# A change to a kernel

A Trainium2 kernel in raw Bass. Each change is traced through the code before it is run; then its result is given, and at the end why.

## The inputs

From the reference program:

~~~python
D_MODEL = 1024
BATCH = 1
SEQ = 256
DEPTH = 1
CHUNK = 64
D_MIX = D_MODEL
GM_GROUPS = 8
GM_GROUP_DIM = 64
GM_WIDTH = GM_GROUPS * GM_GROUP_DIM
GM_BLOCK = 128
DN_HEADS = 4
DN_HEAD_DIM = 128
DN_WIDTH = DN_HEADS * DN_HEAD_DIM
DN_CONV = 4
D_IN = 2 * GM_WIDTH + 4 * DN_WIDTH + 2 * DN_HEADS
D_FF = 2816
EPS = 1e-6
MEM_LEN = 256
FFN_RES_WEIGHT = 0.5
CONV_A_WIDTH = D_MODEL
CONV_A_K = 3
SSM_D_INNER = 2 * D_MODEL
SSM_HEAD_DIM = 64
SSM_HEADS = SSM_D_INNER // SSM_HEAD_DIM
SSM_GROUPS = 4
SSM_STATE = 128
SSM_CONV_K = 4
SSM_CHUNK = 128
SSM_CONV_CH = SSM_D_INNER + 2 * SSM_GROUPS * SSM_STATE
XATTN_HEADS = 4
XATTN_HEAD_DIM = D_MODEL // XATTN_HEADS
XATTN_SCALE = 1.0 / math.sqrt(XATTN_HEAD_DIM)
IN_SIZES = (CONV_A_WIDTH, CONV_A_WIDTH, CONV_A_WIDTH,
            SSM_D_INNER, SSM_CONV_CH, SSM_HEADS,
            D_MODEL, D_MODEL)
D_IN_PROJ = sum(IN_SIZES)
IN_SPLITS = tuple(int(v) for v in np.cumsum(IN_SIZES)[:-1])
_drawn_inputs = setup_inputs
def setup_inputs(seed=0):
    out = dict(first_inputs(seed))
    for name, value in second_inputs(seed + 1).items():
        if name != "x":
            out[name + "_2"] = value
    return out
def setup_inputs(seed=0):
    import zlib
    import numpy as np
    out = dict(_drawn_inputs(seed))
    spreads = {}
    factors = {'gm_ln_g': 2.677,
     'gm_ln_b': 6.944,
     'ffn1_norm_2': 5.396,
     'mix_norm_2': 2.768,
     'ssm_conv_b_2': 4.702,
     'ssm_d_2': 64.0,
     'ssm_norm_2': 19.15,
     'xattn_norm_2': 8.0,
     'mem_norm_2': 8.0,
     'ffn2_norm_2': 21.521,
     'final_norm_2': 7.933}
    for name, (base, spread) in spreads.items():
        noise = np.random.default_rng([zlib.crc32(name.encode()), seed]).standard_normal(out[name].shape)
        drawn = base * np.exp(spread * noise) if base else spread * noise
        out[name] = __import__('jax').numpy.asarray(drawn.astype(out[name].dtype))
    for name, factor in factors.items():
        out[name] = (out[name] * factor).astype(out[name].dtype)
    return out
~~~

## The kernel

This version passes the check below. Parts that the changes do not touch are left out, as marked.

~~~python
from contextlib import ExitStack
import numpy as np
import concourse.bass as bass
from concourse import mybir
F32 = mybir.dt.float32
F32R = mybir.dt.float32r
BF16 = mybir.dt.bfloat16
ALU = mybir.AluOpType
ACT = mybir.ActivationFunctionType
P = 128
T = 256
NT = T // P
D = 1024
KD = D // P
DFF = 2816
KFF = DFF // P
CH = 256
NCH = DFF // CH
RING = 4
SLOT = 2048
EPS = 1e-6
GM_G, GM_C, GM_W = 8, 64, 512
H1, DH1 = 4, 128
TAPS1 = 4
CONV_A_K = 3
SSM_IN, SSM_HD, SSM_H, SSM_G, SSM_N = 2048, 64, 32, 4, 128
HPG = SSM_H // SSM_G
SSM_CONV_K = 4
XH, XDH, MEM = 4, 256, 256
SOLVE_LEVELS = [2 ** i for i in range(7)]
# ... lines 31 to 34 left out
    units, count = {}, [0]
    full = [(0, 1, 2, 3), (4, 5, 6, 7)]
    def add(name, granules=full):
        units[name] = Unit(name, granules, count[0])
# ... lines 39 to 42 left out
        for half in range(2):
# ... lines 44 to 56 left out
    for half in range(2):
# ... lines 58 to 77 left out
def build(nc, w, out, row_scratch):
    units = plan_stream()
# ... lines 80 to 83 left out
        at = place[0]
        place[0] += size + 31 & ~31
        return nc.alloc_sbuf_tensor_at(name, shape, dt, offset=at)
    ident = sb("ident", [P, P])
    up_to = sb("up_to", [P, P])
# ... lines 89 to 98 left out
    minus_half = sb("minus_half", [P, NT * H1])
# ... lines 100 to 131 left out
    def cell(name, n, shape, dt=F32, plus=0):
        return nc.alloc_sbuf_tensor_at(name, shape, dt, offset=scratch + n * CELL + plus)
# ... lines 134 to 141 left out
    work = nc.alloc_psum_tensor("work", [P, 4, 512], F32)
# ... lines 143 to 153 left out
    sq_done, squares = sem("sq_done"), sem("squares")
# ... lines 155 to 162 left out
    S = Signals(nc, ctx)
    block = ctx.enter_context(nc.Block())
    def wait(eng, s, value, it=None, per=0):
# ... lines 166 to 195 left out
    def split_hi(act, u, i, it=None):
        g = u.g + i
        wait(act, raw_ready[g % RING], 16 * (g // RING + 1), it, 16)
        if g >= RING:
            wait(act, gran_done, g - RING + 1, it, RING)
        act.activation(granule(whi, u, i), granule(raw, u, i), ACT.Copy).then_inc(hi_ready, 1)
    def split_lo(eng, u, i, it=None):
        g = u.g + i
        wait(eng, hi_ready, g + 1, it, RING)
        eng.tensor_tensor(granule(wlo, u, i), granule(raw, u, i), granule(whi, u, i).bitcast(F32),
                          ALU.subtract).then_inc(lo_odd if g % 2 else lo_even, 1)
# ... lines 207 to 246 left out
    def square(act, src, total):
        if squared[0]:
            act.wait_ge(squares, squared[0])
        act.activation(junk[:, 0:src.shape[-1]], src, ACT.Square, accum_out=total).then_inc(squares, 1)
        squared[0] += 1
# ... lines 252 to 344 left out
        for half in range(2):
# ... lines 346 to 356 left out
        bank = work[:, c % 2, :]
# ... lines 358 to 384 left out
        for half in range(2):
# ... lines 386 to 418 left out
        def step(c, it=None):
            silu(c - 1, it)
            split_hi(act, units[f"ffn{f}.up{c + 1}"], 0, it)
            round_hidden(c - 1, it)
            split_hi(act, units[f"ffn{f}.up{c + 1}"], 1, it)
# ... lines 424 to 463 left out
    def ffn_vector(dve, f, next_units):
        b = FFN_NORM[f]
        def product(c, it=None):
# ... lines 467 to 474 left out
        def rest_hidden(c, it=None):
# ... lines 476 to 478 left out
            flat = "p k t -> p (k t)"
            dve.tensor_tensor(hid_lo[:, at, :].rearrange(flat), work[:, c % 2, :],
                              hid_hi[:, at, :].rearrange(flat).bitcast(F32), ALU.subtract).then_inc(hidlo_done, 1)
        def step(c, it=None):
            product(c - 1, it)
            split_lo(dve, units[f"ffn{f}.up{c + 1}"], 0, it)
            rest_hidden(c - 1, it)
# ... lines 486 to 514 left out
        def step(c, it=None):
            split_lo(pool, units[f"ffn{f}.up{c + 1}"], 1, it)
# ... lines 517 to 523 left out
        for half in range(2):
# ... lines 525 to 529 left out
    S8 = NT * H1
    proj = cell("proj", 0, [P, 2, NT, 512])
    k_feat = cell("k_feat", 2, [P, H1, T])
    ya_hi = cell("ya_hi", 2, [P, 4, T], F32R)
# ... lines 534 to 540 stand in the diff
    v_beta = cell("v_beta", 7, [P, NT, 512])
    low = cell("low", 8, [P, S8, P])
    o1 = cell("o1", 8, [P, NT, 512])
    attnT = cell("attnT", 9, [P, S8, P])
    lowT = cell("lowT", 10, [P, S8, P])
    inv = cell("inv", 11, [P, S8, P])
    invT = cell("invT", 12, [P, S8, P])
    corr = cell("corr", 13, [P, S8, P])
    o_state = cell("o_state", 13, [P, 512])
    z_act = cell("z_act", 14, [P, NT, 512])
# ... lines 551 to 556 left out
    v_new = cell("v_new", 20, [P, NT, 512])
    yb_hi = cell("yb_hi", 21, [P, 4, T], F32R)
    yb_lo = cell("yb_lo", 22, [P, 4, T], F32R)
    m1_conv = sb_small["m1_conv"]
# ... lines 561 to 585 stand in the diff
    def once(name):
        return S[STEP[name][0] + "_steps"], STEP[name][1]
    def step(name):
        engine, n = STEP[name]
        steps_made[engine] += 1
        assert steps_made[engine] == n, f"{name} is out of order"
        return S[engine + "_steps"]
    dve_count = [0]
    def dlink(op):
        op.then_inc(S["dve_chain"], 1)
        dve_count[0] += 1
        return dve_count[0]
    def dwait(dve, n=None):
        dve.wait_ge(S["dve_chain"], dve_count[0] if n is None else n)
# ... lines 600 to 605 left out
    def plink(op):
        op.then_inc(pool_chain, 1)
        chained[0] += 1
    def pwait(pool):
        pool.wait_ge(pool_chain, chained[0])
    def flat(a):
        return a.rearrange("p a b -> p (a b)")
    def bank(n, k=1):
        return work[:, n, :] if k == 1 else work[:, n:n + k, :].rearrange("p a b -> p (a b)")
    def to_features(pe, src, n):
        for blk in range(4):
            for t in range(NT):
                tr = pe.transpose(work[:, n + blk // 2, (blk % 2) * T + t * P:(blk % 2) * T + (t + 1) * P],
                                  src[:, t, blk * P:(blk + 1) * P], ident[:, :])
        return tr
# ... lines 621 to 626 left out
    def feature_block(n, blk):
        return work[:, n + blk // 2, (blk % 2) * T:(blk % 2 + 1) * T]
    convs = {"act": 0, "dve": 0}
    def conv_first(act, n, dst, taps, weight):
        convs["act"] += 1
        for blk in range(4):
            act.activation(dst[:, blk, :], feature_block(n, blk), ACT.Copy,
                           scale=weight(blk, taps - 1)).then_inc(S["tap_ready"], 1)
    def conv(dve, n, dst, taps, weight):
        last = [0] * 4
        for s in range(1, taps):
            for blk in range(4):
                if s == 1 and blk % 2 == 0:
                    dve.wait_ge(S["tap_ready"], 4 * convs["dve"] + blk + 2)
                if s > 1:
                    dwait(dve, last[blk])
                last[blk] = dlink(dve.scalar_tensor_tensor(
# ... lines 644 to 649 stand in the diff
                load(sp, units["m1." + name], i, w["t_m1_in"][(3, 2, 4, 1, 0, 5)[j]])
        for name in ("out_a", "out_b"):
            for i in range(2):
                load(sp, units["m1." + name], i, w["t_m1_out"][i])
    def narrow(pe, hi, lo, n, dst):
        for t in range(NT):
            tok = slice(t * P, (t + 1) * P)
            for kt in range(KD):
                pe.matmul(dst(t), xT_hi[:, kt, tok], hi[:, kt, :], start=kt == 0, stop=False)
                pe.matmul(dst(t), xT_hi[:, kt, tok], lo[:, kt, :], start=False, stop=False)
                mm = pe.matmul(dst(t), xT_lo[:, kt, tok], hi[:, kt, :], start=False, stop=kt == KD - 1)
# ... lines 661 to 663 left out
    def per_head(pe, t, lhsT, rhs, n):
        for h in range(H1):
            mm = pe.matmul(work[:, n, h * P:(h + 1) * P], lhsT(h), rhs(h), start=True, stop=True)
        return mm
    def level_products(pe, level, part):
        for t in range(NT):
            n = H1 * t
# ... lines 671 to 676 stand in the diff
                pe.wait_ge(S["corr_ready"], NT * (level - 1) + t + 1)
                if level < LEVELS - 1:
                    mm = per_head(pe, t, lambda h: invT[:, n + h, :], lambda h: corr[:, n + h, :], 2 + t)
                    mm.then_inc(S["inv_product"], 1)
            elif level < LEVELS - 1:
                pe.wait_ge(S["inv_ready"], NT * level + t + 1)
# ... lines 683 to 685 left out
            else:
                mm = per_head(pe, t, lambda h: corr[:, n + h, :], lambda h: invT[:, n + h, :], 2 + t)
                mm.then_inc(S["invT_product"], 1)
    def level_updates(dve, level, part):
        mask = level_mask[:, level, :].rearrange("p (a b) -> p a b", a=1).broadcast_to([P, H1, P])
        for t in range(NT):
            n = slice(H1 * t, H1 * t + H1)
            product = work[:, 2 + t, :].rearrange("p (h b) -> p h b", h=H1)
            if part == 0:
                dve.wait_ge(S["corr_product"], NT * (level - 1) + t + 1)
                dve.tensor_tensor(corr[:, n, :], product, mask, ALU.mult).then_inc(S["corr_ready"], 1)
            elif part == 1 and level < LEVELS - 1:
                dve.wait_ge(S["inv_product"], NT * (level - 1) + t + 1)
                dve.tensor_tensor(inv[:, n, :], inv[:, n, :], product, ALU.subtract).then_inc(S["inv_ready"], 1)
            elif part == 2 and level < LEVELS - 1:
                dve.wait_ge(S["invT_product"], NT * (level - 1) + t + 1)
                dve.tensor_copy(invT[:, n, :], product).then_inc(S["invT_ready"], 1)
            elif part == 2:
# ... lines 704 to 710 stand in the diff
        def run(name, j, pre=None):
            if pre is not None:
# ... lines 713 to 719 left out
        def k_features():
            pe.wait_ge(S["proj_ready"], 2)
            to_features(pe, proj[:, 0, :, :], 0).then_inc(step("k_proj_t"), 1)
        def decay_sums():
            pe.wait_ge(params_loaded, 16 * len(PARAMS))
            pe.wait_ge(*once("log_g_ready"))
            pe.matmul(work[:, 3, 32:40], up_to[:, :], log_g, start=True, stop=True)
            pe.matmul(work[:, 3, 40:48], ones[:, :], log_g, start=True, stop=True).then_inc(step("g_sums"), 1)
        def k_tokens():
# ... lines 729 to 734 stand in the diff
            to_features(pe, proj[:, 1, :, :], 0).then_inc(step("q_proj_t"), 1)
        def decay_rows():
            pe.wait_ge(*once("row_ready"))
            pe.wait_ge(*once("k_conv_done"))
# ... lines 739 to 753 stand in the diff
            to_features(pe, proj[:, 0, :, :], 0).then_inc(step("v_proj_t"), 1)
        def low_transposed():
            pe.wait_ge(S["low_ready"], NT)
            for n in range(S8):
                tr = pe.transpose(work[:, 2 + n // H1, (n % H1) * P:(n % H1 + 1) * P], low[:, n, :], ident[:, :])
            tr.then_inc(step("lowT_t"), 1)
        def v_tokens():
            pe.wait_ge(*once("v_feat_ready"))
            to_tokens(pe, v_feat, 0).then_inc(step("v_tok_t"), 1)
        def scores():
# ... lines 764 to 770 stand in the diff
            to_tokens(pe, q_feat, 0).then_inc(step("q_tok_t"), 1)
        def gm_mix():
# ... lines 773 to 775 left out
            for t in range(NT):
                for g in range(GM_G):
                    c = slice(g * GM_C, (g + 1) * GM_C)
                    mm = pe.matmul(work[:, t, c], gm_wT[:, g, :], gm_v[:, t, c], start=True, stop=True)
            mm.then_inc(step("gm_mixed"), 1)
        def ya_features():
# ... lines 782 to 784 left out
        def chain1():
# ... lines 786 to 789 left out
            per_head(pe, 1, lambda h: k_beg[:, h * P:(h + 1) * P], lambda h: invT[:, H1 + h, :],
                     3).then_inc(step("wT_product"), 1)
        def chain2():
# ... lines 793 to 847 stand in the diff
        run("q", 1)
        run("v", 2, lambda: pe.wait_ge(S["acc_read"], 1))
        run("gv", 3, lambda: pe.wait_ge(S["acc_read"], 2))
        run("gu", 4, lambda: pe.wait_ge(S["acc_read"], 3))
        run("z", 5, lambda: pe.wait_ge(S["acc_read"], 4))
        ua, ub = units["m1.out_a"], units["m1.out_b"]
        pe.wait_ge(S["ya_split"], 2)
        pe.wait_ge(S["acc_read"], 5)
# ... lines 856 to 862 stand in the diff
    def m1_scalar(act):
        b = B_MIX1
        wt = lambda base: (lambda blk, tap: m1_conv[:, base + blk, tap:tap + 1])
        def evac(name, j, dst, func=ACT.Copy, signal=None):
            wait_unit_done(act, units["m1." + name])
            for t in range(NT):
                act.activation(dst[:, t, :], m1_banks(j)[t], func, scale=rstd[:, t:t + 1]).then_inc(signal, 1)
            act.wait_ge(signal, evac.counts.setdefault(id(signal), 0) + NT)
            evac.counts[id(signal)] += NT
            act.sem_inc(S["acc_read"], 1)
        evac.counts = {}
# ... lines 874 to 893 left out
        act.wait_ge(*once("a_biased"))
# ... lines 895 to 899 left out
        act.wait_ge(*once("k_proj_t"))
        conv_first(act, 0, k_feat, TAPS1, wt(4))
# ... lines 902 to 933 stand in the diff
        act.wait_ge(*once("v_conv_done"))
        act.activation(flat(v_feat), flat(v_feat), ACT.Silu).then_inc(step("v_feat_ready"), 1)
        evac("gv", 3, gm_v, ACT.Gelu_apprx_tanh, S["gm_v_ready"])
        split_hi(act, units["m1.z"], 0)
# ... lines 938 to 941 left out
        act.sem_inc(step("q_squared"), 1)
# ... lines 943 to 946 left out
                                 bias=gm_shift[:, t:t + 1]))
        await_own(act)
# ... lines 949 to 966 stand in the diff
                n = H1 * t + h
# ... lines 968 to 984 stand in the diff
        square_x(act, B_FFN1, 1)
        act.dma_start(gfinal_row[:, :], w["r_final"][0:1, :].broadcast_to([P, D])).then_inc(final1_loaded, 16)
    def m1_vector(dve):
        b = B_MIX1
        wt = lambda base: (lambda blk, tap: m1_conv[:, base + blk, tap:tap + 1])
        heads = "p (h d) -> p h d"
        def over_d(v):
            return v.rearrange("p (h a) -> p h a", a=1).broadcast_to([P, v.shape[-1], P])
# ... lines 993 to 996 left out
        dve.tensor_tensor(ba_lo, ba_raw, ba_hi.bitcast(F32), ALU.subtract).then_inc(step("ba_split"), 1)
# ... lines 998 to 1002 left out
        dve.sem_inc(step("a_biased"), 1)
# ... lines 1004 to 1007 left out
        dve.sem_inc(step("k_conv_done"), 1)
# ... lines 1009 to 1011 left out
        dwait(dve)
        dlink(dve.scalar_tensor_tensor(out=soft, in0=soft, scalar=0.0, in1=abs_a, op0=ALU.max, op1=ALU.add))
        dve.wait_ge(*once("a_ready"))
        dwait(dve)
        dlink(dve.scalar_tensor_tensor(out=log_g, in0=soft, scalar=-1.0, in1=neg_a, op0=ALU.mult, op1=ALU.mult))
        dwait(dve)
        dve.sem_inc(step("log_g_ready"), 1)
        tri = up_to[:, :].rearrange("p (a b) -> p a b", a=1).broadcast_to([P, S8, P])
# ... lines 1020 to 1030 stand in the diff
            dlink(dve.tensor_tensor(low[:, n, :], over_d(g_col[:, n]),
                                    work[:, t, :].rearrange(heads, h=H1), ALU.subtract))
        dwait(dve)
        dve.sem_inc(step("g_rows_read"), 1)
        dlink(dve.tensor_scalar(flat(attnT), flat(low), -1.0, 0.0, ALU.mult, ALU.min))
        dwait(dve)
# ... lines 1037 to 1094 stand in the diff
            dlink(dve.bn_stats(stats[:, t, :], gm_v[:, t, :]))
        dwait(dve)
        for t in range(NT):
            dlink(dve.bn_aggr(mv[:, t, :], stats[:, t, :]))
# ... lines 1099 to 1135 stand in the diff
                                     in1=flat(yb_hi[:, 2 * j:2 * j + 2, :]).bitcast(F32), op0=ALU.mult,
                                     op1=ALU.subtract).then_inc(S["yb_split"], 1)
        split_lo(dve, units["ffn1.up0"], 0)
# ... lines 1139 to 1141 left out
    def m1_pool(pool):
        def over_d(v):
            return v.rearrange("p (h a) -> p h a", a=1).broadcast_to([P, v.shape[-1], P])
        heads = "p (h d) -> p h d"
        scale2 = 1.0 / DH1
# ... lines 1147 to 1155 stand in the diff
        pool.wait_ge(params_loaded, 16 * len(PARAMS))
# ... lines 1157 to 1176 stand in the diff
                                 over_d(end_decay[:, 0:H1]), ALU.mult))
        pwait(pool)
        pool.sem_inc(S["k_scaled"], 1)
# ... lines 1180 to 1182 left out
        pool.wait_ge(*once("gm_stats"))
# ... lines 1184 to 1209 left out
        pwait(pool)
        pool.wait_ge(S["o_squared"], NT)
        plink(pool.tensor_tensor(o_f, o_f, o_ss, ALU.mult))
        pwait(pool)
        plink(pool.tensor_scalar(o_f, o_f, EPS, None, ALU.add))
        pwait(pool)
        plink(pool.tensor_tensor(o_f, o_f, minus_half[:, 0:S8], ALU.pow))
        pwait(pool)
# ... lines 1218 to 1223 stand in the diff
    HALF = 512
    B_feat = cell("B_feat", 2, [P, SSM_G, T])
    C_feat = cell("C_feat", 3, [P, SSM_G, T])
# ... lines 1227 to 1278 left out
        for half in range(2):
            for i in range(2):
                load(sp, units[f"m2.oa{half}"], i, w["t_m2_oa"][half])
        for half in range(2):
# ... lines 1283 to 1297 left out
    def m2_tensor(pe):
        at = {}
# ... lines 1300 to 1319 left out
        def decay_sums():
            pe.wait_ge(*once("la_ready"))
            pe.matmul(work[:, 3, 0:64], up_to[:, :], la, start=True, stop=True)
            mm = pe.matmul(work[:, 3, 64:128], ones[:, :], la, start=True, stop=True)
            for t in range(NT):
                mm = pe.matmul(work[0:SSM_H, 3, P + t * P:P + (t + 1) * P], la[:, t * SSM_H:(t + 1) * SSM_H],
                               up_to[:, :], start=True, stop=True)
            mm.then_inc(step("dt_sums"), 1)
        def cb_products():
# ... lines 1329 to 1331 left out
            for t in range(NT):
                tok = slice(t * P, (t + 1) * P)
                for g in range(SSM_G):
                    mm = pe.matmul(work[:, 2 + t, g * P:(g + 1) * P], B_feat[:, g, tok], C_feat[:, g, tok],
# ... lines 1336 to 1407 left out
        for half in range(2):
# ... lines 1409 to 1424 left out
        for half in range(2):
# ... lines 1426 to 1435 left out
        for half in range(2):
# ... lines 1437 to 1456 left out
        def evac(name, dst, func=ACT.Copy, scale=None):
            wait_unit_done(act, units["m2." + name])
            for t in range(NT):
                act.activation(dst[:, t, :], m2_banks(name)[t], func,
                               scale=rstd[:, t:t + 1]).then_inc(S["act_read"], 1)
        def split(name, i):
            split_hi(act, units[name], i)
        wt = lambda first: (lambda blk, tap: m_ssm_conv[:, first + blk, tap:tap + 1])
# ... lines 1465 to 1609 left out
        for half in range(2):
# ... lines 1611 to 1647 left out
        for blk in range(4):
# ... lines 1649 to 1661 left out
        wt = lambda first: (lambda blk, tap: m_ssm_conv[:, first + blk, tap:tap + 1])
        per_head = "p (h c) -> p h c"
# ... lines 1664 to 1687 left out
        dve.sem_inc(step("dt_biased"), 1)
        ssm_conv(0, 16)
        dve.wait_ge(*once("dt_ln"))
        dlink(dve.scalar_tensor_tensor(out=dt_, in0=dt_in, scalar=0.0, in1=dt_abs, op0=ALU.max, op1=ALU.add))
# ... lines 1692 to 1704 left out
        dve.sem_inc(step("w_end_in"), 1)
        dve.sem_inc(step("dt_ready"), 1)
# ... lines 1707 to 1720 left out
        dve.sem_inc(step("w_end_ready"), 1)
# ... lines 1722 to 1766 left out
        for half in range(2):
# ... lines 1768 to 1778 left out
        for half in range(2):
# ... lines 1780 to 1814 left out
        per_head = "p (h c) -> p h c"
# ... lines 1816 to 1852 left out
        for blk in range(4):
# ... lines 1854 to 1874 left out
        per_head = "p (h c) -> p h c"
# ... lines 1876 to 1942 left out
        def run(unit, name, xhi, xlo, at, waits=(None, None)):
# ... lines 1944 to 2042 left out
        def evac(unit, name, dst, scale):
            wait_unit_done(act, units["xa." + unit])
            for t in range(NT):
                act.activation(dst[:, t, :], m2_banks(name)[t], ACT.Copy,
                               scale=scale[:, t:t + 1]).then_inc(S["act_read"], 1)
# ... lines 2048 to 2159 left out
    def xa_pool(pool):
        for name in ("k1", "q0", "q1", "v0", "v1", "o_a", "o_b"):
            split_lo(pool, units["xa." + name], 1)
        split_lo(pool, units["ffn3.up0"], 1)
# ... lines 2164 to 2170 stand in the diff
              (m_ssm_conv[:, :, :], w["p_ssm_conv"]), (m_ssm_bias[:, :], w["p_ssm_bias"]),
              (m_conv_a[:, :, :], w["p_conv_a"]), (ssm_gain[:, :], w["p_ssm_gain"]),
              (ssm_rows[:, :, :], everywhere(w["r_ssm"], 3)), (mem_gain[:, :], w["p_mem_gain"])]
    def start_scalar(act):
        act.dma_start(ident[:, :], w["c_ident"]).then_inc(ident_loaded, 16)
# ... lines 2176 to 2272 left out
def constants():
    i, j = np.arange(P)[:, None], np.arange(P)[None, :]
    levels = [((i // s) % 2 == 1) & (j // s == i // s - 1) for s in SOLVE_LEVELS]
# ... lines 2276 to 2282 stand in the diff
    return v.reshape(-1, P).T
def tiles(m, n=512):
    K, N = m.shape
    return m.reshape(K // P, P, N // n, n).transpose(2, 1, 0, 3).reshape(N // n, P, K // P * n)
def ffn_up_tiles(gate, up):
    both = np.stack([m.reshape(KD, P, NCH, CH) for m in (gate, up)], axis=3)
# ... lines 2289 to 2338 left out
~~~

## The check

Each version is built for the chip and then run in the instruction-level simulator with its race detector on. The run must end, and the outputs must be finite and agree with the reference within bounds. A version can fail by a data race, a semaphore race, a deadlock, NaN or inf, wrong values, a read of memory that it has not written, or a refusal by the build. The simulator fills memory that was never written with NaN and refuses most reads of bytes that still belong to an earlier tile. The race detector takes semaphore waits and drains, with what follows from them, as order. Queue order serves between TensorE's matmuls and transposes, except in the row-tile case below; on another engine it does not order a compute instruction's write after an earlier compute instruction's read, whatever the distance. It also counts as data races, when nothing orders them, two engines on one PSUM bank and 32-partition quadrant, reads included; two matmuls from different row tiles of one tiling mode into one bank and quadrant; and two Pool instructions in which different Q7 cores both read or both write the same 16 partitions, the cores being counted from each operand's start partition. A wait on an engine's compute instruction covers its earlier compute instructions. Most reads of SBUF or PSUM bytes last written under another tensor's name are refused, padding included.

## Change 1, to the kernel above

~~~diff
--- before.py
+++ after.py
@@ -534,7 +534,6 @@
     k_tok = cell("k_tok", 3, [P, NT, 512])
     state1 = cell("state1", 3, [P, 512])
     minus_wT = cell("minus_wT", 3, [P, 512], plus=2048)
-    kn_feat = cell("kn_feat", 4, [P, H1, T])
     ya_lo = cell("ya_lo", 4, [P, 4, T], F32R)
     q_feat = cell("q_feat", 5, [P, H1, T])
     v_feat = cell("v_feat", 6, [P, H1, T])
@@ -561,25 +560,25 @@
     gm_bias = sb_small["gm_bias"]
     dn_rows = sb_small["dn_rows"]
     ba_raw, ba_hi, ba_lo, ba = (sb_small[k][:, :, :] for k in ("ba_raw", "ba_hi", "ba_lo", "ba"))
-    sm = cell("sm", 23, [P, 17, NT * H1])
+    sm = cell("sm", 23, [P, 20, NT * H1])
     level_mask = cell("level_mask", 21, [P, 8, P])
-    below = cell("below", 22, [P, P])
     abs_a, soft, beta, log_g, neg_a, g_col, g_last = (sm[:, j, :] for j in range(7))
     exp_g, end_decay, k_ss, k_r, q_ss, q_r, o_ss, o_f, bexp, tanh_b = (sm[:, 7 + j, :] for j in range(10))
+    k_r2, beta_r2, beta_r = (sm[:, 17 + j, :] for j in range(3))
     by_t = "p (t h) -> p t h"
     ONCE = {
       "pe": (
-        "ba_done", "k_proj_t", "g_sums", "k_tok_t", "g_rows", "q_proj_t", "kn_t", "gram_done", "lowT_t",
+        "ba_done", "k_proj_t", "g_sums", "k_tok_t", "g_rows", "gram_done", "q_proj_t", "lowT_t",
         "v_proj_t", "v_tok_t", "scores_done", "q_tok_t", "gm_mixed", "v_new0_product", "wT_product",
-        "ya_t", "state_product", "v_new1_product", "yb_t", "dt_done", "B_tok_t", "dt_sums", "cb_done"),
+        "state_product", "v_new1_product", "ya_t", "yb_t", "dt_done", "B_tok_t", "dt_sums", "cb_done"),
       "act": (
         "ba_rounded", "a_ready", "ba_scaled", "tanh_ready", "ln_ready", "k_feat_ready", "k_squared",
         "decay_exp", "decayT_exp", "exp_g_ready", "q_feat_ready", "v_feat_ready", "q_squared", "gm_scaled",
         "dt_rounded", "a2_ready", "dt_ln", "B_tok_ready", "mem_squared"),
       "dve": (
-        "ba_split", "a_biased", "k_conv_done", "log_g_ready", "row_ready", "g_read", "g_rows_read",
-        "diff_ready", "k_tok_ready", "q_conv_done", "v_conv_done", "gm_stats", "dt_split", "dt_biased",
-        "la_ready", "w_end_in", "dt_ready", "w_end_ready"),
+        "ba_split", "a_biased", "k_conv_done", "log_g_ready", "row_ready", "g_read", "k_tok_ready",
+        "g_rows_read", "diff_ready", "q_conv_done", "v_conv_done", "gm_stats", "dt_split",
+        "dt_biased", "la_ready", "w_end_in", "dt_ready", "w_end_ready"),
     }
     STEP = {name: (engine, n + 1) for engine, names in ONCE.items() for n, name in enumerate(names)}
     steps_made = {engine: 0 for engine in ONCE}
@@ -644,6 +643,17 @@
                     out=dst[:, blk, s:T], in0=feature_block(n, blk)[:, 0:T - s],
                     scalar=weight(blk, taps - 1 - s), in1=dst[:, blk, s:T], op0=ALU.mult, op1=ALU.add))
         convs["dve"] += 1
+    def conv_half(dve, n, dst, taps, weight, half):
+        last = {}
+        dve.wait_ge(S["tap_ready"], 4 * convs["dve"] + 2 * half + 2)
+        for s in range(1, taps):
+            for blk in (2 * half, 2 * half + 1):
+                if s > 1:
+                    dwait(dve, last[blk])
+                last[blk] = dlink(dve.scalar_tensor_tensor(
+                    out=dst[:, blk, s:T], in0=feature_block(n, blk)[:, 0:T - s],
+                    scalar=weight(blk, taps - 1 - s), in1=dst[:, blk, s:T], op0=ALU.mult, op1=ALU.add))
+        convs["dve"] += half
     def m1_loads(sp):
         for j, name in enumerate(("k", "q", "v", "gv", "gu", "z")):
             for i in range(2):
@@ -671,6 +681,8 @@
             if part == 0:
                 pe.wait_ge(S["inv_ready"], NT * (level - 1) + t + 1)
                 pe.wait_ge(S["invT_ready"], NT * (level - 1) + t + 1)
+                if level == 1:
+                    pe.wait_ge(S["lowT_ready"], NT)
                 mm = per_head(pe, t, lambda h: lowT[:, n + h, :], lambda h: inv[:, n + h, :], 2 + t)
                 mm.then_inc(S["corr_product"], 1)
             elif part == 1:
@@ -704,7 +716,7 @@
                 dve.wait_ge(S["invT_product"], NT * (level - 1) + t + 1)
                 dve.tensor_tensor(invT[:, n, :], invT[:, n, :], product, ALU.subtract).then_inc(S["invT_ready"], 1)
     LEVELS = len(SOLVE_LEVELS)
-    LEVEL_STEPS_AT = (0, 0, 0, 0, 0, 0, 0, 1, 1, 1, 2, 1, 2, 1, 2, 1, 2, 2, 2)
+    LEVEL_STEPS_AT = (1, 1, 1, 1, 1, 1, 1, 1, 1, 1, 1, 1, 1, 1, 2, 2)
     STEPS = [(level, part) for level in range(1, LEVELS) for part in range(3)]
     def m1_tensor(pe):
         at = {}
@@ -729,6 +741,12 @@
             pe.wait_ge(*once("k_feat_ready"))
             pe.wait_ge(*once("g_read"))
             to_tokens(pe, k_feat, 2).then_inc(step("k_tok_t"), 1)
+        def gram():
+            pe.wait_ge(*once("k_tok_ready"))
+            for t in range(NT):
+                tok = slice(t * P, (t + 1) * P)
+                mm = per_head(pe, t, lambda h: k_feat[:, h, tok], lambda h: k_feat[:, h, tok], 2 + t)
+            mm.then_inc(step("gram_done"), 1)
         def q_features():
             pe.wait_ge(S["proj_ready"], 4)
             pe.wait_ge(*once("g_rows_read"))
@@ -739,15 +757,6 @@
             pe.matmul(work[:, 0, :], ones[:, :], flat(lowT[:, 0:H1, :]), start=True, stop=True)
             pe.matmul(work[:, 1, :], ones[:, :], flat(lowT[:, H1:S8, :]), start=True,
                       stop=True).then_inc(step("g_rows"), 1)
-        def kn_features():
-            pe.wait_ge(*once("k_tok_ready"))
-            to_features(pe, k_tok, 2).then_inc(step("kn_t"), 1)
-        def gram():
-            pe.wait_ge(S["kn_feat_ready"], 2)
-            for t in range(NT):
-                tok = slice(t * P, (t + 1) * P)
-                mm = per_head(pe, t, lambda h: kn_feat[:, h, tok], lambda h: kn_feat[:, h, tok], 2 + t)
-            mm.then_inc(step("gram_done"), 1)
         def v_features():
             pe.wait_ge(S["proj_ready"], 6)
             pe.wait_ge(*once("q_conv_done"))
@@ -764,7 +773,7 @@
             pe.wait_ge(S["v_beta_ready"], NT)
             for t in range(NT):
                 tok = slice(t * P, (t + 1) * P)
-                mm = per_head(pe, t, lambda h: kn_feat[:, h, tok], lambda h: q_feat[:, h, tok], t)
+                mm = per_head(pe, t, lambda h: k_feat[:, h, tok], lambda h: q_feat[:, h, tok], t)
             mm.then_inc(step("scores_done"), 1)
         def q_tokens():
             pe.wait_ge(S["attnT_ready"], NT)
@@ -793,55 +802,60 @@
             pe.wait_ge(S["v_new_ready"], 1)
             per_head(pe, 0, lambda h: k_dec[:, h * P:(h + 1) * P], lambda h: v_new[:, 0, h * P:(h + 1) * P],
                      2).then_inc(step("state_product"), 1)
-            pe.wait_ge(S["ya_split"], 2)
+            pe.wait_ge(S["state_ready"], 1)
+            pe.wait_ge(S["attnT_ready"], NT)
             per_head(pe, 0, lambda h: attnT[:, h, :], lambda h: v_new[:, 0, h * P:(h + 1) * P],
-                     0).then_inc(S["o_products"], 1)
+                     3).then_inc(S["o_products"], 1)
         def chain3():
             pe.wait_ge(S["state_ready"], 2)
             for h in range(H1):
                 c = slice(h * P, (h + 1) * P)
-                pe.matmul(work[:, 3, c], invT[:, H1 + h, :], v_beta[:, 1, c], start=True, stop=False)
-                mm = pe.matmul(work[:, 3, c], minus_wT[:, c], state1[:, c], start=False, stop=True)
+                pe.matmul(work[:, 2, c], invT[:, H1 + h, :], v_beta[:, 1, c], start=True, stop=False)
+                mm = pe.matmul(work[:, 2, c], minus_wT[:, c], state1[:, c], start=False, stop=True)
             mm.then_inc(step("v_new1_product"), 1)
+            pe.wait_ge(S["o_raw"], 1)
             per_head(pe, 1, lambda h: q_feat[:, h, tok1], lambda h: state1[:, h * P:(h + 1) * P],
-                     1).then_inc(S["o_products"], 1)
+                     3).then_inc(S["o_products"], 1)
         def chain4():
             pe.wait_ge(S["v_new_ready"], 2)
             per_head(pe, 1, lambda h: attnT[:, H1 + h, :], lambda h: v_new[:, 1, h * P:(h + 1) * P],
                      2).then_inc(S["o_products"], 1)
         def yb_features():
             pe.wait_ge(S["yb_ready"], NT)
+            pe.wait_ge(S["ya_split"], 2)
             to_features(pe, z_act, 0).then_inc(step("yb_t"), 1)
         at[("k", 0, 1)] = lambda: transpose_x(pe, B_MIX1, 1)
         at[("q", 0, 0)] = k_features
         at[("q", 1, 3)] = decay_sums
         at[("v", 0, 0)] = k_tokens
         at[("v", 0, 1)] = decay_rows
+        at[("v", 0, 3)] = gram
         at[("v", 1, 0)] = q_features
-        at[("v", 1, 1)] = kn_features
-        at[("v", 1, 3)] = gram
-        at[("gv", 0, 1)] = low_transposed
-        at[("gv", 0, 2)] = v_features
+        at[("v", 1, 2)] = low_transposed
         def both(a, b):
             def run_both():
                 a()
                 b()
             return run_both
-        spots = [(n, i, k) for n in ("gv", "gu", "z", "out_a") for i in range(2) for k in range(4)]
+        spots = [(n, i, k) for n in ("gv", "gu") for i in range(2) for k in range(4)]
         steps = iter(STEPS)
         for spot, count in zip(spots, LEVEL_STEPS_AT):
             some = [next(steps) for _ in range(count)]
             def levels(some=some):
                 for level, part in some:
                     level_products(pe, level, part)
-            if count:
-                at[spot] = levels
-        for spot, side in ((("gu", 0, 0), v_tokens), (("gu", 0, 1), scores), (("gu", 0, 2), q_tokens),
-                           (("z", 0, 1), gm_mix), (("z", 1, 0), ya_features)):
-            at[spot] = both(side, at[spot]) if spot in at else side
-        for spot, side in zip((("z", 0, 3), ("z", 1, 2), ("out_a", 0, 0), ("out_a", 0, 2)),
-                              (chain1, chain2, chain3, chain4)):
-            at[spot] = side
+            at[spot] = levels
+        assert next(steps, None) is None
+        for spot, side in ((("gv", 0, 3), v_features), (("gu", 0, 1), v_tokens), (("gu", 0, 2), scores),
+                           (("gu", 0, 3), q_tokens)):
+            at[spot] = both(side, at[spot])
+        at[("z", 0, 0)] = gm_mix
+        at[("z", 0, 1)] = chain1
+        at[("z", 0, 3)] = chain2
+        at[("z", 1, 0)] = chain3
+        at[("z", 1, 1)] = ya_features
+        at[("z", 1, 2)] = chain4
+        at[("out_a", 1, 1)] = yb_features
         run("k", 0)
         pe.wait_ge(*once("ba_split"))
         narrow(pe, ba_hi, ba_lo, 8, lambda t: work[:, 3, 8 * t:8 * t + 8]).then_inc(step("ba_done"), 1)
@@ -856,7 +870,6 @@
         multiply(pe, ua, 0, ya_hi, ya_lo, pair(1), True, False, None, {k: at[("out_a", 0, k)] for k in range(4) if ("out_a", 0, k) in at})
         pe.wait_ge(S["acc_read"], 6)
         multiply(pe, ua, 1, ya_hi, ya_lo, pair(0), True, False, None, {k: at[("out_a", 1, k)] for k in range(4) if ("out_a", 1, k) in at})
-        yb_features()
         pe.wait_ge(S["yb_split"], 2)
         multiply(pe, ub, 0, yb_hi, yb_lo, pair(1), False, True, k0=4)
         multiply(pe, ub, 1, yb_hi, yb_lo, pair(0), False, True, None, {1: lambda: transpose_x(pe, B_FFN1, 0)}, k0=4)
@@ -902,32 +915,32 @@
         act.wait_ge(*once("k_conv_done"))
         act.activation(flat(k_feat), flat(k_feat), ACT.Silu).then_inc(step("k_feat_ready"), 1)
         split_hi(act, units["m1.v"], 1)
-        act.wait_ge(*once("k_tok_t"))
         for n in range(S8):
-            square(act, work[:, 2 + n // H1, (n % H1) * P:(n % H1 + 1) * P], k_ss[:, n:n + 1])
+            if n % H1 == 0:
+                act.wait_ge(S["k_tok_copied"], n // H1 + 1)
+            square(act, k_tok[:, n // H1, (n % H1) * P:(n % H1 + 1) * P], k_ss[:, n:n + 1])
         act.wait_ge(squares, squared[0])
         act.sem_inc(step("k_squared"), 1)
         evac("q", 1, proj[:, 1, :, :], signal=S["proj_ready"])
-        split_hi(act, units["m1.gv"], 0)
         act.wait_ge(*once("diff_ready"))
         act.activation(flat(low), flat(low), ACT.Exp).then_inc(step("decay_exp"), 1)
         act.activation(flat(attnT), flat(attnT), ACT.Exp).then_inc(step("decayT_exp"), 1)
         act.wait_ge(*once("g_read"))
         alink(act.activation(exp_g, g_col, ACT.Exp))
         act.activation(end_decay, end_decay, ACT.Exp).then_inc(step("exp_g_ready"), 1)
+        split_hi(act, units["m1.gv"], 0)
         act.wait_ge(*once("q_proj_t"))
         conv_first(act, 0, q_feat, TAPS1, wt(0))
         split_hi(act, units["m1.gv"], 1)
-        act.wait_ge(*once("kn_t"))
-        for j in range(2):
-            act.activation(flat(kn_feat[:, 2 * j:2 * j + 2, :]), bank(2 + j), ACT.Copy).then_inc(S["kn_feat_ready"], 1)
+        act.wait_ge(*once("lowT_t"))
+        for t in range(NT):
+            if t == 1:
+                act.wait_ge(S["lowT_read"], 1)
+            act.activation(flat(lowT[:, H1 * t:H1 * t + H1, :]), bank(2 + t), ACT.Copy).then_inc(S["lowT_ready"], 1)
         evac("v", 2, proj[:, 0, :, :], signal=S["proj_ready"])
+        split_hi(act, units["m1.gu"], 0)
         act.wait_ge(*once("q_conv_done"))
         act.activation(flat(q_feat), flat(q_feat), ACT.Silu).then_inc(step("q_feat_ready"), 1)
-        split_hi(act, units["m1.gu"], 0)
-        act.wait_ge(*once("lowT_t"))
-        for t in range(NT):
-            act.activation(flat(lowT[:, H1 * t:H1 * t + H1, :]), bank(2 + t), ACT.Copy).then_inc(S["lowT_ready"], 1)
         act.wait_ge(*once("v_proj_t"))
         conv_first(act, 0, v_feat, TAPS1, wt(8))
         split_hi(act, units["m1.gu"], 1)
@@ -949,18 +962,18 @@
         act.sem_inc(step("gm_scaled"), 1)
         evac("gu", 4, gm_u, ACT.Gelu_apprx_tanh, S["gm_u_ready"])
         split_hi(act, units["m1.out_a"], 0)
-        act.wait_ge(*once("ya_t"))
-        for j in range(2):
-            act.activation(flat(ya_hi[:, 2 * j:2 * j + 2, :]), bank(j), ACT.Copy).then_inc(S["ya_rounded"], 1)
         act.wait_ge(*once("v_new0_product"))
         act.activation(v_new[:, 0, :], bank(2), ACT.Copy).then_inc(S["v_new_ready"], 1)
         act.wait_ge(*once("wT_product"))
         act.activation(minus_wT[:, :], bank(3), ACT.Copy, scale=-1.0).then_inc(S["state_ready"], 1)
-        split_hi(act, units["m1.out_a"], 1)
         act.wait_ge(*once("state_product"))
         act.activation(state1[:, :], bank(2), ACT.Copy).then_inc(S["state_ready"], 1)
-        evac("z", 5, z_act, ACT.Silu, S["z_ready"])
-        split_hi(act, units["m1.out_b"], 0)
+        split_hi(act, units["m1.out_a"], 1)
+        act.wait_ge(*once("v_new1_product"))
+        act.activation(v_new[:, 1, :], bank(2), ACT.Copy).then_inc(S["v_new_ready"], 1)
+        act.wait_ge(*once("ya_t"))
+        for j in range(2):
+            act.activation(flat(ya_hi[:, 2 * j:2 * j + 2, :]), bank(j), ACT.Copy).then_inc(S["ya_rounded"], 1)
         def square_o(t):
             act.wait_ge(S["o_raw"], t + 1)
             for h in range(H1):
@@ -968,17 +981,17 @@
                 square(act, o1[:, t, h * P:(h + 1) * P], o_ss[:, n:n + 1])
             act.wait_ge(squares, squared[0])
             act.sem_inc(S["o_squared"], 1)
-        act.wait_ge(*once("v_new1_product"))
-        act.activation(v_new[:, 1, :], bank(3), ACT.Copy).then_inc(S["v_new_ready"], 1)
         square_o(0)
         square_o(1)
+        evac("z", 5, z_act, ACT.Silu, S["z_ready"])
+        split_hi(act, units["m1.out_b"], 0)
         split_hi(act, units["m1.out_b"], 1)
-        u = units["ffn1.up0"]
-        split_hi(act, u, 0)
         act.wait_ge(*once("yb_t"))
         for j in range(2):
             act.activation(flat(yb_hi[:, 2 * j:2 * j + 2, :]), bank(j), ACT.Copy,
                            scale=dn_gain[:, :]).then_inc(S["yb_rounded"], 1)
+        u = units["ffn1.up0"]
+        split_hi(act, u, 0)
         square_x(act, B_FFN1, 0)
         round_xt(act, B_FFN1, 0)
         split_hi(act, u, 1)
@@ -1020,11 +1033,16 @@
         dve.tensor_tensor(lowT[:, :, :], tri, over_d(log_g), ALU.mult).then_inc(step("row_ready"), 1)
         dve.wait_ge(*once("g_sums"))
         dlink(dve.tensor_copy(g_col, work[:, 3, 32:40]))
-        dlink(dve.tensor_copy(g_last, work[:, 3, 40:48]))
-        dwait(dve)
-        dlink(dve.tensor_tensor(end_decay, g_last, g_col, ALU.subtract))
+        dwait(dve)
+        dlink(dve.tensor_tensor(end_decay, work[:, 3, 40:48], g_col, ALU.subtract))
         dwait(dve)
         dve.sem_inc(step("g_read"), 1)
+        dve.wait_ge(*once("k_tok_t"))
+        for t in range(NT):
+            dlink(dve.tensor_copy(k_tok[:, t, :], bank(2 + t)))
+            dwait(dve)
+            dve.sem_inc(S["k_tok_copied"], 1)
+        dve.sem_inc(step("k_tok_ready"), 1)
         dve.wait_ge(*once("g_rows"))
         for t in range(NT):
             n = slice(H1 * t, H1 * t + H1)
@@ -1037,58 +1055,76 @@
         dlink(dve.tensor_scalar(flat(low), flat(low), 0.0, None, ALU.min))
         dwait(dve)
         dve.sem_inc(step("diff_ready"), 1)
-        dve.wait_ge(S["k_scale_ready"], 1)
-        for t in range(NT):
-            dlink(dve.tensor_tensor(k_tok[:, t, :].rearrange(heads, h=H1), work[:, 2 + t, :].rearrange(heads, h=H1),
-                                    over_d(k_r[:, H1 * t:H1 * t + H1]), ALU.mult))
-        dwait(dve)
-        dve.sem_inc(step("k_tok_ready"), 1)
-        split_lo(dve, units["m1.gv"], 0)
+        dve.wait_ge(*once("k_squared"))
+        dlink(dve.tensor_scalar(k_r2, k_ss, EPS, None, ALU.add))
+        dwait(dve)
+        dlink(dve.reciprocal(k_r2, k_r2))
+        dwait(dve)
+        dlink(dve.tensor_tensor(beta_r2, beta, k_r2, ALU.mult))
+        dwait(dve)
+        dve.sem_inc(S["beta_r2_ready"], 1)
+        dve.wait_ge(*once("gram_done"))
         dve.wait_ge(*once("decay_exp"))
         for n in range(S8):
-            dlink(dve.scalar_tensor_tensor(out=low[:, n, :], in0=low[:, n, :], scalar=beta[:, n:n + 1],
-                                           in1=below[:, :], op0=ALU.mult, op1=ALU.mult))
-        dwait(dve)
-        dve.wait_ge(*once("q_proj_t"))
-        conv(dve, 0, q_feat, TAPS1, wt(0))
-        dwait(dve)
-        dve.sem_inc(step("q_conv_done"), 1)
-        dve.wait_ge(*once("gram_done"))
+            st = dve.scalar_tensor_tensor(out=low[:, n, :], in0=work[:, 2 + n // H1, (n % H1) * P:(n % H1 + 1) * P],
+                                          scalar=beta_r2[:, n:n + 1], in1=low[:, n, :], op0=ALU.mult, op1=ALU.mult)
+            if n % H1 == H1 - 1:
+                st.then_inc(S["low_ready"], 1)
+        eye = ident[:, :].rearrange("p (a b) -> p a b", a=1).broadcast_to([P, H1, P])
+        m0 = level_mask[:, 0, :].rearrange("p (a b) -> p a b", a=1).broadcast_to([P, H1, P])
+        m0T = level_mask[:, 7, :].rearrange("p (a b) -> p a b", a=1).broadcast_to([P, H1, P])
+        dve.wait_ge(S["low_ready"], NT)
         for t in range(NT):
             n = slice(H1 * t, H1 * t + H1)
-            dve.tensor_tensor(flat(low[:, n, :]), flat(low[:, n, :]), bank(2 + t), ALU.mult).then_inc(S["low_ready"], 1)
-        split_lo(dve, units["m1.gu"], 0)
-        eye = ident[:, :].rearrange("p (a b) -> p a b", a=1).broadcast_to([P, H1, P])
-        for t in range(NT):
+            dlink(dve.tensor_tensor(inv[:, n, :], low[:, n, :], m0, ALU.mult))
+        split_lo(dve, units["m1.gv"], 0)
+        dve.wait_ge(*once("lowT_t"))
+        for t in (1, 0):
             n = slice(H1 * t, H1 * t + H1)
-            dve.wait_ge(S["level0_masked"], t + 1)
+            product = work[:, 2 + t, :].rearrange("p (h b) -> p h b", h=H1)
+            if t == 0:
+                dve.wait_ge(S["lowT_ready"], 1)
+            dlink(dve.tensor_tensor(invT[:, n, :], product, m0T, ALU.mult))
+            dwait(dve)
+            dve.sem_inc(S["lowT_read"], 1)
+        for t in range(NT):
+            n = slice(H1 * t, H1 * t + H1)
             dve.tensor_tensor(inv[:, n, :], eye, inv[:, n, :], ALU.subtract).then_inc(S["inv_ready"], 1)
-        dve.wait_ge(*once("v_proj_t"))
-        conv(dve, 0, v_feat, TAPS1, wt(8))
-        dwait(dve)
-        dve.sem_inc(step("v_conv_done"), 1)
-        for t in range(NT):
-            n = slice(H1 * t, H1 * t + H1)
-            dve.wait_ge(S["level0_masked"], NT + t + 1)
             dve.tensor_tensor(invT[:, n, :], eye, invT[:, n, :], ALU.subtract).then_inc(S["invT_ready"], 1)
         steps = iter(STEPS)
         def level_steps(k):
             for _ in range(k):
                 level_updates(dve, *next(steps))
         level_steps(1)
+        dve.wait_ge(*once("q_proj_t"))
+        conv_half(dve, 0, q_feat, TAPS1, wt(0), 0)
+        level_steps(2)
+        conv_half(dve, 0, q_feat, TAPS1, wt(0), 1)
+        dwait(dve)
+        dve.sem_inc(step("q_conv_done"), 1)
+        level_steps(1)
+        split_lo(dve, units["m1.gu"], 0)
+        level_steps(1)
+        dve.wait_ge(*once("v_proj_t"))
+        conv_half(dve, 0, v_feat, TAPS1, wt(8), 0)
+        level_steps(2)
+        conv_half(dve, 0, v_feat, TAPS1, wt(8), 1)
+        dwait(dve)
+        dve.sem_inc(step("v_conv_done"), 1)
+        level_steps(3)
         dve.wait_ge(*once("v_tok_t"))
+        dve.wait_ge(S["k_scale_ready"], 1)
         for t in range(NT):
             dve.tensor_tensor(v_beta[:, t, :].rearrange(heads, h=H1), bank(t).rearrange(heads, h=H1),
-                              over_d(beta[:, H1 * t:H1 * t + H1]), ALU.mult).then_inc(S["v_beta_ready"], 1)
+                              over_d(beta_r[:, H1 * t:H1 * t + H1]), ALU.mult).then_inc(S["v_beta_ready"], 1)
         level_steps(1)
         dve.wait_ge(S["decayT_masked"], 1)
         dve.wait_ge(*once("scores_done"))
         for t in range(NT):
             n = slice(H1 * t, H1 * t + H1)
             dve.tensor_tensor(flat(attnT[:, n, :]), flat(attnT[:, n, :]), bank(t), ALU.mult).then_inc(S["attnT_ready"], 1)
-        level_steps(3)
+        level_steps(1)
         split_lo(dve, units["m1.z"], 0)
-        level_steps(1)
         stats, mv = sb_small["stats"], sb_small["mv"]
         dve.wait_ge(S["gm_v_ready"], NT)
         for t in range(NT):
@@ -1099,37 +1135,35 @@
         dwait(dve)
         dve.sem_inc(step("gm_stats"), 1)
         level_steps(6)
-        level_steps(4)
         bias = gm_bias[:, :].rearrange("p (g a) -> p g a", a=1).broadcast_to([P, GM_G, GM_C])
         groups = "p (g c) -> p g c"
         dve.wait_ge(*once("gm_mixed"))
         for t in range(NT):
             dve.tensor_tensor(gm_v[:, t, :].rearrange(groups, g=GM_G), bank(t).rearrange(groups, g=GM_G),
                               bias, ALU.add).then_inc(S["gm_biased"], 1)
-        level_steps(2)
         split_lo(dve, units["m1.out_a"], 0)
+        dve.wait_ge(S["o_products"], 1)
+        dve.tensor_copy(o1[:, 0, :], bank(3)).then_inc(S["o_raw"], 1)
+        dve.wait_ge(S["o_products"], 2)
+        dlink(dve.tensor_tensor(o_state[:, :].rearrange(heads, h=H1), bank(3).rearrange(heads, h=H1),
+                                over_d(exp_g[:, H1:2 * H1]), ALU.mult))
         for j in range(2):
             dve.wait_ge(S["ya_rounded"], j + 1)
             dve.tensor_tensor(flat(ya_lo[:, 2 * j:2 * j + 2, :]), bank(j),
                               flat(ya_hi[:, 2 * j:2 * j + 2, :]).bitcast(F32), ALU.subtract).then_inc(S["ya_split"], 1)
-        dve.wait_ge(S["o_products"], 1)
-        dve.tensor_copy(o1[:, 0, :], bank(0)).then_inc(S["o_raw"], 1)
-        dve.wait_ge(S["o_products"], 2)
-        dlink(dve.tensor_tensor(o_state[:, :].rearrange(heads, h=H1), bank(1).rearrange(heads, h=H1),
-                                over_d(exp_g[:, H1:2 * H1]), ALU.mult))
-        dwait(dve)
-        split_lo(dve, units["m1.out_b"], 0)
+        dwait(dve)
         dve.wait_ge(S["o_products"], 3)
         dve.tensor_tensor(o1[:, 1, :], o_state[:, :], bank(2), ALU.add).then_inc(S["o_raw"], 1)
         dve.wait_ge(S["z_ready"], NT)
+        dve.wait_ge(S["o_scale_ready"], 1)
         dve.wait_ge(S["o_raw"], NT)
         for t in range(NT):
-            dlink(dve.tensor_tensor(z_act[:, t, :], z_act[:, t, :], o1[:, t, :], ALU.mult))
-        dwait(dve)
-        dve.wait_ge(S["o_scale_ready"], 1)
-        for t in range(NT):
-            gated = z_act[:, t, :].rearrange(heads, h=H1)
-            dve.tensor_tensor(gated, gated, over_d(o_f[:, H1 * t:H1 * t + H1]), ALU.mult).then_inc(S["yb_ready"], 1)
+            for h in range(H1):
+                n, c = H1 * t + h, slice(h * P, (h + 1) * P)
+                st = dve.scalar_tensor_tensor(out=z_act[:, t, c], in0=o1[:, t, c], scalar=o_f[:, n:n + 1],
+                                              in1=z_act[:, t, c], op0=ALU.mult, op1=ALU.mult)
+            st.then_inc(S["yb_ready"], 1)
+        split_lo(dve, units["m1.out_b"], 0)
         for j in range(2):
             dve.wait_ge(S["yb_rounded"], j + 1)
             dve.scalar_tensor_tensor(out=flat(yb_lo[:, 2 * j:2 * j + 2, :]), in0=bank(j), scalar=dn_gain[:, :],
@@ -1147,9 +1181,12 @@
         split_lo(pool, units["m1.q"], 1)
         split_lo(pool, units["m1.v"], 1)
         pool.wait_ge(*once("k_squared"))
-        plink(pool.tensor_scalar(k_ss, k_ss, EPS, None, ALU.add))
+        plink(pool.tensor_scalar(k_r, k_ss, EPS, None, ALU.add))
         pwait(pool)
-        plink(pool.tensor_tensor(k_r, k_ss, minus_half[:, 0:S8], ALU.pow))
+        plink(pool.tensor_tensor(k_r, k_r, minus_half[:, 0:S8], ALU.pow))
+        pwait(pool)
+        pool.wait_ge(S["beta_r2_ready"], 1)
+        plink(pool.tensor_tensor(beta_r, beta, k_r, ALU.mult))
         pwait(pool)
         pool.sem_inc(S["k_scale_ready"], 1)
         split_lo(pool, units["m1.gv"], 1)
@@ -1157,20 +1194,11 @@
         pool.wait_ge(*once("decayT_exp"))
         tri = up_to[:, :].rearrange("p (a b) -> p a b", a=1).broadcast_to([P, S8, P])
         pool.tensor_tensor(attnT[:, :, :], attnT[:, :, :], tri, ALU.mult).then_inc(S["decayT_masked"], 1)
-        m0 = level_mask[:, 0, :].rearrange("p (a b) -> p a b", a=1).broadcast_to([P, H1, P])
-        m0T = level_mask[:, 7, :].rearrange("p (a b) -> p a b", a=1).broadcast_to([P, H1, P])
-        for t in range(NT):
-            n = slice(H1 * t, H1 * t + H1)
-            pool.wait_ge(S["low_ready"], t + 1)
-            pool.tensor_tensor(inv[:, n, :], low[:, n, :], m0, ALU.mult).then_inc(S["level0_masked"], 1)
-        for t in range(NT):
-            n = slice(H1 * t, H1 * t + H1)
-            pool.wait_ge(S["lowT_ready"], t + 1)
-            pool.tensor_tensor(invT[:, n, :], lowT[:, n, :], m0T, ALU.mult).then_inc(S["level0_masked"], 1)
         split_lo(pool, units["m1.gu"], 1)
         pool.wait_ge(*once("exp_g_ready"))
-        plink(pool.tensor_tensor(bexp, beta, exp_g, ALU.mult))
+        plink(pool.tensor_tensor(bexp, beta_r2, exp_g, ALU.mult))
         pwait(pool)
+        pool.wait_ge(*once("k_tok_ready"))
         plink(pool.tensor_tensor(k_beg[:, :].rearrange(heads, h=H1), k_tok[:, 1, :].rearrange(heads, h=H1),
                                  over_d(bexp[:, H1:2 * H1]), ALU.mult))
         plink(pool.tensor_tensor(k_dec[:, :].rearrange(heads, h=H1), k_tok[:, 0, :].rearrange(heads, h=H1),
@@ -1218,6 +1246,7 @@
         plink(pool.tensor_tensor(o_f, o_f, q_r, ALU.mult))
         pwait(pool)
         pool.sem_inc(S["o_scale_ready"], 1)
+        pool.wait_ge(S["yb_ready"], NT)
         split_lo(pool, units["m1.out_b"], 1)
         split_lo(pool, units["ffn1.up0"], 1)
         reciprocal_rms(pool, B_FFN1)
@@ -2164,7 +2193,7 @@
         reciprocal_rms(pool, B_FFN3)
     def everywhere(a, n):
         return a.rearrange("(o a) h -> o a h", o=1).broadcast_to([P, n, a.shape[-1]])
-    PARAMS = [(up_to[:, :], w["c_up_to"]), (below[:, :], w["c_below"]),
+    PARAMS = [(up_to[:, :], w["c_up_to"]),
               (level_mask[:, :, :], w["c_levels"]), (ba_raw[:, :, :], w["p_ba"]), (m1_conv[:, :, :], w["p_m1_conv"]),
               (gm_bias[:, :], w["p_gm_bias"]), (gm_wT[:, :, :], w["p_gm_wT"]), (dn_gain[:, :], w["p_dn_gain"]),
               (gm_rows[:, :, :], everywhere(w["r_gm"], 2)), (dn_rows[:, :, :], everywhere(w["r_dn"], 2)),
@@ -2276,7 +2305,6 @@
     return {
         "c_ident": (i == j).astype(np.float32),
         "c_up_to": (i <= j).astype(np.float32),
-        "c_below": (i > j).astype(np.float32),
         "c_levels": np.stack(levels + [levels[0].T], axis=1).astype(np.float32),
     }
 def by_partition(v):
~~~

### Trace

1. Hunks in order.
- `kn_feat` goes; `sm` grows from 17 to 20 rows (`k_r2`, `beta_r2`, `beta_r`); `below` goes; the step tables are reordered.
- `conv_half` is added (`tap_ready`, banks 0/1).
- `level_products` gains a `lowT_ready` wait; `LEVEL_STEPS_AT` is new.
- PE: `gram` and `scores` read `k_feat`; chains 2 and 3 change banks; hooks are rearranged.
- ACT: squares read `k_tok`; the lowT copy waits `lowT_read`; chain copies and `ya`, `z`, `yb` work move.
- DVE: `k_tok` becomes a plain copy; `k_r2`, `low`, `inv`, `invT` are made here; convs interleave with levels; gating is fused.
- Pool: `k_r`, `beta_r`, new `bexp`, masks gone, a wait on `yb_ready`. `c_below` goes.

2. Does the algebra survive unnormalised keys? Let r be `k_r`. The old matrix was beta_i r_i r_j K_ij D_ij; the new one is beta_i r_i^2 K_ij D_ij, that is R L R^-1. Its inverse is R inv R^-1. `v_beta` uses beta*r, and `bexp` uses beta*r^2*exp_g on raw `k_tok`, so both right sides carry R and `v_new` becomes r*v. `scores` and `k_dec` use raw k, which needs exactly that r. The output is the same.

3. Does losing `below` leak the upper triangle? `low` is clamped by `min 0` before Exp, so entries above the diagonal are finite. `inv` starts as eye minus low*m0. At level s, `inv` is block diagonal with blocks of s, and `corr` is masked to an odd block row and the previous block column. Its sum takes only low[i,k] with k in that earlier block. Unmasked entries meet zeros or masks, so values hold.

4. Step order, asserted at build. PE: k_proj_t at (q,0,0), g_sums, k_tok_t, g_rows, gram_done (v,0,3), q_proj_t (v,1,0), lowT_t (v,1,2), v_proj_t (gv,0,3), v_tok_t, scores_done, q_tok_t (gu,0,1..3), gm_mixed (z,0,0), v_new0/wT (z,0,1), state (z,0,3), v_new1 (z,1,0), ya_t (z,1,1), yb_t (out_a,1,1). This matches the tuple. DVE emits g_read, k_tok_ready, g_rows_read, diff_ready, in agreement. The 16 spots hold 14 ones and two twos, 18 steps, equal to 6*3. DVE makes 1+2+1+1+2+3+1+1+6 = 18.

5. Key path. PE transposes k into banks 2/3 after `g_read`. DVE copies bank 2, `dwait`, increments `k_tok_copied` to 1, then bank 3 to 2. ACT squares `k_tok` after those values, reading SBUF only. `gram` overwrites banks 2/3 after `k_tok_ready`, which follows both copies. The `end_decay` subtraction has one PSUM input and reads `g_col` after `dwait`. `g_last` is no longer written; no printed line reads it, and the omitted lines cannot be checked.

6. Who orders `beta` now that DVE no longer waits on `k_scale_ready` first? Pool's printed lines before `k_squared` hold only splits, so Pool does not write it there. Its writer is in left-out lines, and the DVE read follows several `dwait`s. Pool reads `beta` after `beta_r2_ready`. `k_ss` is only read by both engines, and Pool writes `k_r` instead.

7. `low` and its transpose. DVE waits `gram_done` and `decay_exp`; each stt has one PSUM input. `low_ready` rises at n=3 and n=7. PE transposes after 2, so the gram banks are read out, and DVE's own `inv` read waits `low_ready` 2. Then DVE takes t=1, bank 3, while ACT takes t=0, bank 2. ACT's bank 3 waits `lowT_read` 1; DVE's bank 2 waits `lowT_ready` 1. Neither circular nor colliding. Level 1 writes bank 2 only after `inv_ready` 1, `invT_ready` 1 and `lowT_ready` 2: all four reads are finished. Both subtractions follow a `dwait`.

8. `conv_half`: after k, `convs["dve"]` is 1. q halves wait 6 and 8; `+= half` leaves 1, then 2; v halves wait 10 and 12. Half 0 reads bank 0 while ACT may be on bank 1. Taps s=2 and s=3 wait for `last[blk]`. `q_conv_done` follows a full `dwait` and gates the v transposes.

9. Could the interleaving deadlock? DVE does L1P0 (gv,0,0), q half 0, L1P1, L1P2 (gv,0,2), q half 1, `q_conv_done`; PE then runs v_features and L2P0. Before that ACT evacuates v and splits gu0, then applies SiLU to q and waits for `v_proj_t`. DVE goes on: L2P1, v half 0, L2P2, L3P0, v half 1, then L3P1, L3P2 and L4P0. L4P0 sits after v_tokens, whose `v_feat_ready` needs only `v_conv_done`, already signalled. Then v_beta, L4P1 after scores, attnT, L4P2 after q_tokens. The last six steps fill gu half 1. No wait points forward.

10. Chains. v_new0 is in bank 2 and wT in bank 3. State in bank 2 waits `v_new_ready` 1; the attn product in bank 3 waits `state_ready` 1, ACT's read of bank 3. v_new1 in bank 2 waits `state_ready` 2. The second bank 3 product waits `o_raw` 1. Chain 4 in bank 2 waits `v_new_ready` 2. The entry waits of chain1 are left out. Each start=True group closes before the next clears the bank's bits, which is how the Trainium skill's PSUM page describes safe use of one bank.

11. Aliases. `ya_hi` shares cell 2 with `k_feat`; its last read, `scores`, is earlier on PE than `ya_t`, for which ACT waits. `state1` and `minus_wT` replace `k_tok`; the products they copy need `k_dec` and `k_beg`, made from it. `o1` replaces `low` after `o_products`. `yb_hi` replaces `level_mask` after `yb_t`, past all levels. `sm` is 20*8*4 = 640 bytes; another tensor in cell 23 would be in unprinted lines.

12. Tail. ACT evacuates z after square_o(1), which needs `o_products` 3 from (z,1,2), before PE needs `acc_read` 6. yb_features waits `yb_ready` 2, from DVE after `o_scale_ready`, itself after `o_squared` 2. Pool's added wait on `yb_ready` holds only out_b half 1, consumed after yb_t. DVE splits out_b0 after gating; ACT's hi half is already issued. ACT holds ffn1.up0 until `yb_t`, on which nothing earlier depends. Its ring slot needs out_a0, finished before (out_a,1,1).

13. Weighing. No fault was found. The riskiest new access is the shared reading of banks 2/3 by ACT and DVE after `lowT_t`, closed by `act.wait_ge(S["lowT_read"], 1)` and `dve.wait_ge(S["lowT_ready"], 1)`. The remaining doubt is in omitted cells and waits. The forecast is a pass.

Verdict before the run: it passes the check (chance of passing: 85 in 100).

### Result

The version passed the check. It also gave the right result on a Trainium2 chip.

## Why change 1 passed

A near version failed with a data race:

~~~text
PsumBankConflict: PSUM bank conflict (core 0): Activation READ(work) and the earlier DVE READ(work) both use PSUM bank 6, partitions 0-31, and nothing orders them: the earlier instruction is DVE instruction #97 and engine Activation is only synchronized with DVE instructions through #96.
Prior Instruction I-2569 : DVE TensorCopy wait:S[pe_steps]>=4 out=[dt.float32@k_tok_98_set:[[1024, 128], [1, 512]]] in=[dt.float32@work_set+1024:[[2048, 128], [1, 512]]]  update:S[dve_chain]++1
[cut]
~~~

From that version to this one:

~~~diff
--- before.py
+++ after.py
@@ -743,5 +743,4 @@
             to_tokens(pe, k_feat, 2).then_inc(step("k_tok_t"), 1)
         def gram():
-            pe.wait_ge(*once("k_squared"))
             pe.wait_ge(*once("k_tok_ready"))
             for t in range(NT):
@@ -917,7 +916,8 @@
         act.activation(flat(k_feat), flat(k_feat), ACT.Silu).then_inc(step("k_feat_ready"), 1)
         split_hi(act, units["m1.v"], 1)
-        act.wait_ge(*once("k_tok_t"))
         for n in range(S8):
-            square(act, work[:, 2 + n // H1, (n % H1) * P:(n % H1 + 1) * P], k_ss[:, n:n + 1])
+            if n % H1 == 0:
+                act.wait_ge(S["k_tok_copied"], n // H1 + 1)
+            square(act, k_tok[:, n // H1, (n % H1) * P:(n % H1 + 1) * P], k_ss[:, n:n + 1])
         act.wait_ge(squares, squared[0])
         act.sem_inc(step("k_squared"), 1)
@@ -935,4 +935,6 @@
         act.wait_ge(*once("lowT_t"))
         for t in range(NT):
+            if t == 1:
+                act.wait_ge(S["lowT_read"], 1)
             act.activation(flat(lowT[:, H1 * t:H1 * t + H1, :]), bank(2 + t), ACT.Copy).then_inc(S["lowT_ready"], 1)
         evac("v", 2, proj[:, 0, :, :], signal=S["proj_ready"])
@@ -1039,5 +1041,6 @@
         for t in range(NT):
             dlink(dve.tensor_copy(k_tok[:, t, :], bank(2 + t)))
-        dwait(dve)
+            dwait(dve)
+            dve.sem_inc(S["k_tok_copied"], 1)
         dve.sem_inc(step("k_tok_ready"), 1)
         dve.wait_ge(*once("g_rows"))
@@ -1077,9 +1080,12 @@
         split_lo(dve, units["m1.gv"], 0)
         dve.wait_ge(*once("lowT_t"))
-        for t in range(NT):
+        for t in (1, 0):
             n = slice(H1 * t, H1 * t + H1)
             product = work[:, 2 + t, :].rearrange("p (h b) -> p h b", h=H1)
+            if t == 0:
+                dve.wait_ge(S["lowT_ready"], 1)
             dlink(dve.tensor_tensor(invT[:, n, :], product, m0T, ALU.mult))
-        dwait(dve)
+            dwait(dve)
+            dve.sem_inc(S["lowT_read"], 1)
         for t in range(NT):
             n = slice(H1 * t, H1 * t + H1)
~~~

The easiest break is two engines reading one PSUM bank. In the near version, ACT squared keys straight from `work[:, 2 + n // H1, ...]` while DVE copied `bank(2 + t)` into `k_tok`. Both waited only for `k_tok_t`. The message names the DVE side: the TensorCopy at `work_set+1024` after `pe_steps>=4`, the t=0 copy. ACT was ordered with DVE only through #96, not #97. It gives no access pattern for the ACT read, only `work` and bank 6. That is a square on `work[:, 2, ...]`: ACT's next printed read of that bank, the `lowT` copy, comes after its wait for `diff_ready`, which follows the DVE copy.

Here ACT waits `S["k_tok_copied"], n // H1 + 1` and squares `k_tok` in SBUF. The DVE copies are therefore the only reads of the key transposes, and DVE increments that semaphore only after a `dwait` on each copy.

The low transposes need two readers, because ACT copies them to `lowT` and DVE masks them into `invT`. DVE goes `for t in (1, 0)` while ACT goes 0, 1. `lowT_read` 1 releases bank 3 to ACT, and `lowT_ready` 1 releases bank 2 to DVE. The near version lacked these waits too; the printed message does not reach that place, so its failure there is not run.

The rule is in the message and in the Trainium skill's "PSUM — Partial Sum Buffer", which counts a ScalarE read against a VectorE read as a collision.

The trace in hindsight. The forecast was right. Steps 5 and 7 decided it: the squares read SBUF, and the two low-transpose banks are exchanged by opposite waits. Step 13 named the second pair as riskiest; the near version's reported failure was at the first, which step 5 had closed.

Step 12 is false where it says the added wait "holds only out_b half 1": `split_lo(pool, units["ffn1.up0"], 1)` and `reciprocal_rms(pool, B_FFN1)` also stand behind it. No cycle follows.

Steps 5, 6, 10 and 11 rested partly on left-out lines: readers of `g_last`, the writer of `beta`, chain1's entry waits and other tenants of cell 23. The pass settles these for the simulated run, and the chip's right result agrees.

To carry over. When a change gives a PSUM bank a second reading engine, look for a semaphore between the two reads themselves; a shared wait on the TensorE producer does not order them.
